# A change to a kernel

A Trainium2 kernel in Tile. Each change is traced through the code before it is run; then its result is given, and at the end why.

## The inputs

From the reference program:

~~~python
D_MODEL = 2048
BATCH = 1
SEQ = 512
DEPTH = 1
HEAD_DIM = 128
N_HEADS_A = D_MODEL // 256
N_KV_A = max(1, N_HEADS_A // 4)
N_HEADS_B = D_MODEL // 256
GRID_W = 64
NA_ROWS = 8
NA_COLS = 16
Q_BLOCK = 128
ROPE_THETA = 10000.0
ROPE_AXIS_DIM = HEAD_DIM // 2
D_FF = -(-(8 * D_MODEL) // (3 * 256)) * 256
NORM_EPS = 1e-6
IN_SPLITS = (
    N_HEADS_A * HEAD_DIM,
    N_KV_A * HEAD_DIM,
    N_KV_A * HEAD_DIM,
    N_HEADS_B * HEAD_DIM,
    N_HEADS_B * HEAD_DIM,
    N_HEADS_B * HEAD_DIM,
    D_MODEL,
    D_MODEL,
)
D_IN = sum(IN_SPLITS)
kernel_name = "hybrid_gqa_natten_gated_encoder_block"
_drawn_inputs = setup_inputs
def setup_inputs(seed: int = 0) -> dict:
    key = jax.random.key(seed)
    ks = jax.random.split(key, 20)
    f32 = jnp.float32
    D = D_MODEL
    def w(k, shape, fan_in):
        return jax.random.normal(k, shape, f32) * (fan_in ** -0.5)
    def gain(k, shape):
        return 1.0 + 0.05 * jax.random.normal(k, shape, f32)
    return {
        "x": jax.random.normal(ks[0], (BATCH, SEQ, D), f32),
        "c": jax.random.normal(ks[1], (BATCH, D), f32),
        "w_ada": w(ks[2], (DEPTH, D, 6 * D), D) * 0.5,
        "b_ada": 0.02 * jax.random.normal(ks[3], (DEPTH, 6 * D), f32),
        "norm1_w": gain(ks[4], (DEPTH, D)),
        "w_in": w(ks[5], (DEPTH, D, D_IN), D),
        "q_norm_w": gain(ks[6], (DEPTH, HEAD_DIM)),
        "k_norm_w": gain(ks[7], (DEPTH, HEAD_DIM)),
        "nat_rpb": 0.1 * jax.random.normal(ks[8], (DEPTH, N_HEADS_B, 2 * NA_ROWS - 1, 2 * NA_COLS - 1), f32),
        "w_oa": w(ks[9], (DEPTH, N_HEADS_A * HEAD_DIM, D), N_HEADS_A * HEAD_DIM),
        "w_ob": w(ks[10], (DEPTH, N_HEADS_B * HEAD_DIM, D), N_HEADS_B * HEAD_DIM),
        "w_out": w(ks[11], (DEPTH, D, D), D),
        "norm2_w": gain(ks[12], (DEPTH, D)),
        "w_ffn_gate": w(ks[13], (DEPTH, D, D_FF), D),
        "w_ffn_up": w(ks[14], (DEPTH, D, D_FF), D),
        "w_ffn_down": w(ks[15], (DEPTH, D_FF, D), D_FF),
        "final_w": gain(ks[16], (D,)),
    }
def setup_inputs(seed=0):
    import zlib
    import numpy as np
    out = dict(_drawn_inputs(seed))
    spreads = {}
    factors = {'b_ada': 3.074,
     'norm1_w': 8.0,
     'q_norm_w': 8.0,
     'k_norm_w': 8.0,
     'nat_rpb': 8.0,
     'norm2_w': 3.782}
    for name, (base, spread) in spreads.items():
        noise = np.random.default_rng([zlib.crc32(name.encode()), seed]).standard_normal(out[name].shape)
        drawn = base * np.exp(spread * noise) if base else spread * noise
        out[name] = __import__('jax').numpy.asarray(drawn.astype(out[name].dtype))
    for name, factor in factors.items():
        out[name] = (out[name] * factor).astype(out[name].dtype)
    return out
~~~

## The kernel

This version passes the check below. Parts that the changes do not touch are left out, as marked.

~~~python
import functools
import itertools
from contextlib import ExitStack
import numpy as np
import concourse.bass as bass
import concourse.tile as tile
from concourse import mybir
from concourse._compat import with_exitstack
from concourse.masks import make_identity
F32 = mybir.dt.float32
F32R = mybir.dt.float32r
AF = mybir.ActivationFunctionType
ALU = mybir.AluOpType
AX = mybir.AxisListType
P = 128
D = 2048
T = 512
NT = T // P
KT = D // P
HD = 128
GRID_W = 64
ROWS = T // GRID_W
WIN = 16
HALF = WIN // 2
DFF = 5632
FT = DFF // P
EPS = 1e-6
SCALE = HD ** -0.5
NEG = -1.0e30
QA, KA, VA, QB, KB, VB, GA, GB = 0, 1024, 1280, 1536, 2560, 3584, 4608, 6656
RPB_R, RPB_C = 2 * ROWS - 1, 2 * WIN - 1
TB_PAD = 240
TB_LEN = 945
TB_RUN = 720
def token_order(a):
    n, d = a.shape
    return np.ascontiguousarray(a.reshape(ROWS, GRID_W, d).transpose(1, 0, 2)).reshape(n, d)
def grid_order(a):
    n, d = a.shape
    return np.ascontiguousarray(a.reshape(GRID_W, ROWS, d).transpose(1, 0, 2)).reshape(n, d)
def rope_tables():
    t = np.arange(T)
    row = (t // GRID_W).astype(np.float32)
    col = (t % GRID_W).astype(np.float32)
    ax = HD // 2
    inv = (np.float32(10000.0) ** (-np.arange(0, ax, 2, dtype=np.float32) / np.float32(ax))).astype(np.float32)
    ang = np.concatenate([row[:, None] * inv[None], col[:, None] * inv[None]], axis=-1).astype(np.float32)
    cos = np.repeat(np.cos(ang).astype(np.float32), 2, axis=1)
    sin = np.repeat(np.sin(ang).astype(np.float32), 2, axis=1)
    sin[:, 0::2] *= -1.0
    both = np.concatenate([token_order(cos), token_order(sin)], axis=1)
    return np.ascontiguousarray(both.reshape(NT, P, 2 * HD).transpose(1, 0, 2)).reshape(P, NT * 2 * HD)
def window_masks():
    def block(i, b0, b1):
        m = np.full((P, (b1 - b0) * P), NEG, np.float32)
        for p in range(P):
            col = i * WIN + p // ROWS
            cs = min(max(col - HALF, 0), GRID_W - WIN)
            for kc in range((i + b0) * WIN, (i + b1) * WIN):
                if cs <= kc < cs + WIN:
                    o = (kc - (i + b0) * WIN) * ROWS
                    m[p, o:o + ROWS] = 0.0
        return m
    return np.concatenate([block(1, -1, 2), block(0, 0, 2), block(NT - 1, -1, 1)], axis=1)
@with_exitstack
def encoder_block(ctx: ExitStack, tc, xp, c, w_mod, w_gmod, b_ada, norm1_w, w_in, q_norm_w, k_norm_w, tb,
                  w_oa, w_ob, w_out, norm2_w, w_gate, w_up, w_down, final_w, rope, wmask, out):
    nc = tc.nc
    V, S, G = nc.vector, nc.scalar, nc.gpsimd
    const = ctx.enter_context(tc.tile_pool(name="const", bufs=1))
    small = ctx.enter_context(tc.tile_pool(name="small", bufs=4))
    ps = ctx.enter_context(tc.tile_pool(name="ps", bufs=1, space=bass.MemoryType.PSUM))
    edge = ctx.enter_context(tc.tile_pool(name="edge", bufs=1, side="right"))
    edge.tile([P, 56], F32, name="edge")
    wp = tc.alloc_tile_pool(name="wp", bufs=3, side="right")
    io = tc.alloc_tile_pool(name="io", bufs=3, side="right")
    wbufs = {"raw": 4, "w": 3, "pad": 0, "at": 0}
    def wtile(tag):
        at = wbufs["at"]
        return wp.tile([P, 1024 + wbufs["pad"]], F32R, tag=tag, name=tag, bufs=wbufs["w"])[:, at:at + 1024]
    dram = ctx.enter_context(tc.tile_pool(name="dram", bufs=1, space=bass.MemoryType.DRAM))
    def bank(tag):
        return ps.tile([P, 512], F32, tag=tag, name=tag, bufs={"mm": 4, "S": 2, "T": 1, "Y": 1}[tag])
    const.tile([P, 88], F32, name="left_edge")
    ident = const.tile([P, P], F32, name="ident")
    make_identity(nc, ident)
    ones = const.tile([P, P], F32, name="ones")
    V.memset(ones, 1.0)
    ones_r = const.tile([P, P], F32R, name="ones_r")
    V.tensor_copy(ones_r, ones)
    def split(hi, lo, src, eng=V):
        ins = S.activation(hi, src, AF.Copy)
        if wbufs.get("pin"):
            tc.keep_in_program_order(ins)
        eng.tensor_sub(lo, src, hi)
    def pair(pool, tag, width, bufs):
        return (pool.tile([P, width], F32R, tag=tag + "h", name=tag + "h", bufs=bufs),
                pool.tile([P, width], F32R, tag=tag + "l", name=tag + "l", bufs=bufs))
    def mm3(o, lh, ll, rh, rl, start, stop, **kw):
        nc.tensor.matmul(o, lh, rh, start=start, stop=False, **kw)
        nc.tensor.matmul(o, lh, rl, start=False, stop=False, **kw)
        nc.tensor.matmul(o, ll, rh, start=False, stop=stop, **kw)
    def unit(w, k0, nk, c0, ncol, buf=()):
        pool, tag, bufs = buf or (wp, "raw", wbufs["raw"])
        raw = pool.tile([P, 1024], F32, tag=tag, name=tag, bufs=bufs)
        r3 = raw[:, :nk * ncol].rearrange("p (k n) -> p k n", k=nk)
        nc.sync.dma_start(r3, w[k0 * P:(k0 + nk) * P, c0:c0 + ncol].rearrange("(k p) n -> p k n", p=P))
        return raw[:, :nk * ncol], r3
    def wsplit(w, k0, nk, c0, ncol, eng=V):
        raw, _ = unit(w, k0, nk, c0, ncol)
        hi, lo = wtile("whi"), wtile("wlo")
        split(hi[:, :nk * ncol], lo[:, :nk * ncol], raw, eng)
        v = lambda t: t[:, :nk * ncol].rearrange("p (k n) -> p k n", k=nk)
        return v(hi), v(lo)
    bg = []
    later = []
    between = []
    def step():
        if between:
            (between.pop(0) or (lambda: None))()
    def pump():
        while later:
            later.pop(0)()
        if bg:
            try:
                next(bg[0])
            except StopIteration:
                bg.pop(0)
                pump()
    def form1(ws, c0, g, xs, banks, evac, eng=V):
        nk = 8 // g
        n = len(xs)
        for k0 in range(0, n, nk):
# ... lines 134 to 143 left out
        for wi, bs in enumerate(banks):
            for j in range(g):
                evac(wi, j, bs[j])
    def form2(w, c0, xs, evac, r0=0, eng=V, tiles=range(NT), tags=("mm",) * NT):
        n = len(xs)
        banks = {i: bank(t) for i, t in zip(tiles, tags)}
        for k0 in range(0, n, 2):
# ... lines 151 to 161 left out
    def rsqrt_mean(ssq, n, width):
        ms = small.tile([P, 24], F32, tag="ms", name="ms")[:, :width]
        r = small.tile([P, 24], F32, tag="rr", name="rr")[:, :width]
        t = small.tile([P, 24], F32, tag="rt", name="rt")[:, :width]
        V.tensor_scalar(ms, ssq, 1.0 / n, EPS, op0=ALU.mult, op1=ALU.add)
        S.activation(t, ms, AF.Sqrt)
        V.reciprocal(r, t)
        V.tensor_mul(t, r, r)
        V.tensor_mul(t, t, ms)
        V.tensor_scalar(t, t, -0.5, 1.5, op0=ALU.mult, op1=ALU.add)
        V.tensor_mul(r, r, t)
        return r
    def square(src, acc):
        junk = io.tile([P, 512], F32, tag="io", name="junk")
        S.activation(junk, src, AF.Square, accum_out=acc)
    def row_rstd(acc):
        ssq = small.tile([P, 1], F32, tag="ssq", name="ssq")
        V.reduce_sum(ssq, acc, axis=AX.X)
        return rsqrt_mean(ssq, D, 1)
    p_h = tc.alloc_tile_pool(name="p_h", bufs=1, side="left")
    p_cb = tc.alloc_tile_pool(name="p_cb", bufs=1, side="left")
    cb = p_cb.tile([P, D], F32, name="cb")
    p_q = tc.alloc_tile_pool(name="p_q", bufs=1, side="left")
    p_x = tc.alloc_tile_pool(name="p_x", bufs=1, side="right")
    vrow = io.tile([P, 512], F32, tag="io", name="vrow")[:112, :P]
    row = lambda ap: ap.rearrange("o (k p) -> (o k) p", p=P)
    crow = p_x.tile([1, D], F32, name="crow")
    nc.scalar.dma_start(crow, c)
    nc.scalar.dma_start(vrow[0:16], row(c))
    nc.scalar.dma_start(vrow[16:32], row(norm1_w))
    nc.scalar.dma_start(vrow[32:48], row(norm2_w))
    nc.scalar.dma_start(vrow[48:80], row(b_ada[:, 0:2 * D]))
    nc.scalar.dma_start(vrow[80:112], row(b_ada[:, 3 * D:5 * D]))
    vps = bank("Y")
    nc.tensor.transpose(vps[:, :112], vrow, ident[:112, :112])
    vec = const.tile([P, 112], F32, name="vec")
    V.tensor_copy(vec, vps[:, :112])
    cact = const.tile([P, KT], F32, name="cact")
    S.activation(cact, vec[:, 0:16], AF.Silu)
    n1, n2 = vec[:, 16:32], vec[:, 32:48]
    b_sh1, b_sc1, b_sh2, b_sc2 = (vec[:, 48 + 16 * i:64 + 16 * i] for i in range(4))
    s1 = const.tile([P, KT], F32, name="s1")
    t1 = const.tile([P, KT], F32, name="t1")
    s2 = const.tile([P, KT], F32, name="s2")
    t2 = const.tile([P, KT], F32, name="t2")
    for b_s in (b_sc1, b_sc2):
        V.tensor_scalar(b_s, b_s, 1.0, None, op0=ALU.add)
    abuf = []
    def gate_sums(g, q, acc):
        G.memset(acc, 0.0)
        col = (2 + 3 * g) * D + q * 512
        nc.sync.dma_start(acc[0:1, :], b_ada[:, col:col + 512])
        for k0 in range(0, KT, 2):
            _, r3 = unit(w_gmod, k0, 2, g * D + q * 512, 512, abuf)
            for e in range(2):
                tc.keep_in_program_order(V.scalar_tensor_tensor(
                    acc, r3[:, e], cact[:, k0 + e:k0 + e + 1], acc, op0=ALU.mult, op1=ALU.add))
            yield
    def gate_row(dst, q, acc, tag):
        hi, lo = (io.tile([P, 512], F32R, tag="io", name="ada_s") for _ in range(2))
        split(hi, lo, acc)
        y = bank(tag)
        nc.tensor.matmul(y, ones_r, hi, start=True, stop=False)
        nc.tensor.matmul(y, ones_r, lo, start=False, stop=True)
        o = io.tile([P, 512], F32, tag="io", name="ada_o")
        S.activation(o[0:1, :], y[0:1, :], AF.Copy)
        nc.sync.dma_start(dst[q], o[0:1, :])
    def gate1(q):
        acc = io.tile([P, 512], F32, tag="acc", name="acc", bufs=2)
        yield from gate_sums(0, q, acc)
        yield
        yield
        gate_row(g1_d, q, acc, "Y")
        yield
    def c_rows(cb, crow):
        for q in range(4):
            b = bank("S")
            nc.tensor.matmul(b, ones[0:1, :], crow[:, q * 512:(q + 1) * 512], start=True, stop=True)
            S.activation(cb[:, q * 512:(q + 1) * 512], b, AF.Silu)
    def ada_mod(m, k, cb, to, pool, tag, bufs):
        s, b_s, nw, t, b_t = to
        y = small.tile([P, 2, 2], F32, tag="mod", name="mod")
        for j in range(2):
            r0 = (2 * m + 1 - j) * D + k * P
            for e in range(2):
                es = slice(e * 1024, (e + 1) * 1024)
                raw = pool.tile([P, 1024], F32, tag=tag, name="araw", bufs=bufs)
                nc.sync.dma_start(raw, w_mod[r0:r0 + P, es])
                tc.keep_in_program_order(V.scalar_tensor_tensor(
                    raw, raw, 1.0, cb[:, es], op0=ALU.mult, op1=ALU.mult, accum_out=y[:, e, j:j + 1]))
                if j == 0 or e == 0:
                    yield
        with tc.high_priority():
            z = small.tile([P, 2], F32, tag="modz", name="modz")
            V.tensor_add(z, y[:, 0], y[:, 1])
            V.scalar_tensor_tensor(s[:, k:k + 1], z[:, 0:1], b_s[:, k:k + 1], nw[:, k:k + 1], op0=ALU.add, op1=ALU.mult)
            V.tensor_add(t[:, k:k + 1], z[:, 1:2], b_t[:, k:k + 1])
        yield
    def rows(dst, src):
        for q in range(4):
            nc.sync.dma_start(dst[:, q * 512:(q + 1) * 512], src[q].partition_broadcast(P).rearrange("p o d -> p (o d)"))
    st = lambda dt: p_q.tile([P, 512], dt, tag="st", name="st", bufs=2 * NT)
    q_acc = [st(F32) for _ in range(NT)]
    rp = p_q.tile([P, NT, 2, HD], F32, name="rp")
    xplace = {(i, q): f"h{8 + 2 * q + i // 2}{'hl'[i % 2]}" for i in range(NT) for q in range(3)}
    xt = [[p_h.tile([P, 512], F32, tag=xplace[i, q], name=f"xt{i}{q}") if q < 3 else
           p_x.tile([P, 512], F32, name=f"xt{i}{q}") for q in range(4)] for i in range(NT)]
    c_rows(cb, crow)
    ssq4 = small.tile([P, NT], F32, tag="ssq4", name="ssq4", bufs=1)
    mv = small.tile([P, NT, 2], F32, tag="mv", name="mv", bufs=1)
    sq = small.tile([P, NT, 2], F32, tag="sq", name="sq", bufs=1)
    for i in range(NT):
        bn = small.tile([P, 2, 6], F32, tag="bn", name="bn")
        for q in (2, 0, 3, 1):
            nc.sync.dma_start(xt[i][q], xp[i * P:(i + 1) * P, q * 512:(q + 1) * 512])
            if q < 2:
                square(xt[i][q], sq[:, i, q:q + 1])
            else:
                V.bn_stats(bn[:, q - 2], xt[i][q])
        V.bn_aggr(mv[:, i], bn)
    V.tensor_mul(ssq4, mv[:, :, 0], mv[:, :, 0])
    V.tensor_add(ssq4, ssq4, mv[:, :, 1])
    V.scalar_tensor_tensor(ssq4, ssq4, 1024.0, sq[:, :, 0], op0=ALU.mult, op1=ALU.add)
    V.tensor_add(ssq4, ssq4, sq[:, :, 1])
    r4 = rsqrt_mean(ssq4, D, NT)
    def scale_x(q):
        for i in range(NT):
            if q == 0 or i % 2:
                S.activation(xt[i][q], xt[i][q], AF.Copy, scale=r4[:, i:i + 1])
            else:
                V.tensor_scalar(xt[i][q], xt[i][q], r4[:, i:i + 1], None, op0=ALU.mult)
    scale_x(0)
    hT = []
    sg_a = [dram.tile([P, T], F32, name=f"sga{j}") for j in range(KT)]
    sg_b = [dram.tile([P, T], F32, name=f"sgb{j}") for j in range(KT)]
    keep = {GA + 512 * n: sg_a[4 * n:4 * n + 4] for n in range(4)}
    accs = {QA: q_acc} | {c0: [p_x.tile([P, T], F32, name=f"acc{c0}_{j}") for j in range(4)] for c0 in keep}
    EARLY, MID, LATE = (0, 1, 2, 4, 8, 12, 16), (0, 2, 4, 8, 12, 16), (0, 4, 8, 12, 16)
    kv_b = [bank("mm") for _ in range(NT)]
    turn = itertools.cycle("SST")
    def ada1(k):
        for _ in ada_mod(0, k, cb, (s1, b_sc1, n1, t1, b_sh1), p_x, "araw", 4):
            pass
    def h_tile(k):
        with tc.high_priority():
            tp = bank("Y")
            for i in range(NT):
                nc.tensor.transpose(tp[:, i * P:(i + 1) * P], xt[i][k // 4][:, k % 4 * P:(k % 4 + 1) * P], ident)
            hf = io.tile([P, T], F32, tag="io", name="hf")
            S.activation(hf, tp, AF.Identity, scale=s1[:, k:k + 1], bias=t1[:, k:k + 1])
            hT.append(pair(p_h, f"h{k}", T, 1))
            split(*hT[k], hf)
    kv = []
    for k in range(KT):
        if k % 2 == 0:
            whi, wlo = wsplit(w_in, k, 2, KA, 512)
        if k == 0:
            ada1(0)
        if k % 4 == 1 and k < 13:
            scale_x(k // 4 + 1)
        h_tile(k)
        if k == 0:
            ada1(1)
        for i in range(NT):
            sl = slice(i * P, (i + 1) * P)
            mm3(kv_b[i], hT[k][0][:, sl], hT[k][1][:, sl], whi[:, k % 2], wlo[:, k % 2], k == 0, k == KT - 1)
# ... lines 328 to 331 left out
        for c0, acc in accs.items():
            ends = {QA: EARLY, GA: MID}.get(c0, LATE)
            if k + 1 not in ends:
                continue
            a0 = ends[ends.index(k + 1) - 1]
            ws = {}
            for k0 in range(a0, k + 1, 2):
                m = min(2, k + 1 - k0)
                hi, lo = wsplit(w_in, k0, m, c0, 512)
                ws.update({k0 + e: (hi[:, e], lo[:, e]) for e in range(m)})
            for i in range(4):
                sl = slice(i * P, (i + 1) * P)
                b = bank(next(turn))
                for kk in range(a0, k + 1):
                    (wh, wl), (hh, hl) = ws[kk], hT[kk]
                    if c0 == QA:
                        mm3(b, hh[:, sl], hl[:, sl], wh, wl, kk == a0, kk == k)
                    else:
                        mm3(b, wh[:, sl], wl[:, sl], hh, hl, kk == a0, kk == k)
                if a0 == 0:
                    S.activation(acc[i], b, AF.Copy)
                else:
                    V.tensor_add(acc[i], acc[i], b)
                if k == KT - 1 and c0 in keep:
                    nc.sync.dma_start(keep[c0][i], acc[i])
        if k + 2 < KT:
            ada1(k + 2)
    p_x.release()
    def keep_gate(dst):
        def evac(w, j, b):
            o = io.tile([P, T], F32, tag="go", name="go", bufs=2)
            V.tensor_copy(o, b)
            nc.sync.dma_start(dst[j], o)
        return evac
    def gates(dst, base, j0, j1, eng=V):
        for j in range(j0, j1, 2):
            form1([w_in], base + j * P, 2, hT, [[bank("mm"), bank("mm")]], keep_gate(dst[j:]), eng)
    p_a = tc.alloc_tile_pool(name="p_a", bufs=1, side="right")
    nc.sync.dma_start(rp, rope.rearrange("p (i s d) -> p i s d", i=NT, s=2))
    nw = {}
    for nm, w in (("q", q_norm_w), ("k", k_norm_w)):
        nw[nm] = p_q.tile([P, HD], F32, name=f"nw{nm}")
        nc.sync.dma_start(nw[nm], w.partition_broadcast(P).rearrange("p o d -> p (o d)"))
    def head_ssq(src, nh, acc):
        for h in range(nh):
            junk = io.tile([P, 512], F32, tag="io", name="junk")[:, :HD]
            S.activation(junk, src[:, h * HD:(h + 1) * HD], AF.Square, accum_out=acc[:, h:h + 1])
    def norm_rope(src, nh, i, r, w, dst):
# ... lines 380 to 382 left out
        a, b, rot = (p_a.tile([P, 512], F32, tag="rt", name="rt", bufs=3) for _ in range(3))
# ... lines 384 to 390 left out
        tp = bank("T")
        for h in range(nh):
            nc.tensor.transpose(tp[:, h * P:(h + 1) * P], a[:, h * HD:(h + 1) * HD], ident)
        hi, lo = (d.rearrange("p (h t) -> p h t", h=nh)[:, :, i * P:(i + 1) * P] for d in dst)
        split(hi, lo, h3(tp))
    kT = pair(p_a, "k", 2 * T, 1)
    def rstds(srcs, nh):
        ssq = small.tile([P, 16], F32, tag="ssq16", name="ssq16")[:, :NT * nh]
        for i, src in enumerate(srcs):
            head_ssq(src, nh, ssq[:, nh * i:nh * i + nh])
        r = rsqrt_mean(ssq, HD, NT * nh)
        return [r[:, nh * i:nh * i + nh] for i in range(NT)]
# ... lines 403 to 409 left out
    q1 = [p_a.tile([P, 512], F32, tag="q1", name="q1", bufs=NT) for _ in range(NT)]
# ... lines 411 to 417 left out
    y_d = [dram.tile([P, T], F32, name=f"y{h}") for h in range(16)]
    def keep_y(h, yb):
        o = io.tile([P, T], F32, tag="y", name="yo", bufs=2)
        S.activation(o, yb, AF.Copy)
        nc.scalar.dma_start(y_d[h], o)
    def softmax(pool, src, scale, w, bufs=2):
        mx = small.tile([P, 1], F32, tag="mx", name="mx")
        V.reduce_max(mx, src, axis=AX.X)
        V.tensor_scalar(mx, mx, -scale, None, op0=ALU.mult)
        e = pool.tile([P, 512], F32, tag="e", name="e", bufs=bufs)[:, :w]
        sm = small.tile([P, 1], F32, tag="sm", name="sm")
        S.activation(e, src, AF.Exp, bias=mx, scale=scale, accum_out=sm)
        rs = small.tile([P, 1], F32, tag="rs", name="rs")
# ... lines 431 to 469 left out
    g1_d = [dram.tile([1, 512], F32, name=f"g1d{q}") for q in range(4)]
    g2_d = [dram.tile([1, 512], F32, name=f"g2d{q}") for q in range(4)]
    p_ar = tc.alloc_tile_pool(name="p_ar", bufs=1, side="right")
# ... lines 473 to 476 left out
    p_b = tc.alloc_tile_pool(name="p_b", bufs=1, side="right")
    msk = p_b.tile([P, 7 * P], F32, name="msk")
    nc.sync.dma_start(msk, wmask)
    KR = [(0, 2), (0, 3), (1, 4), (2, 4)]
    MS = [3 * P, 0, 0, 5 * P]
    def bias_of(h):
        raw = p_b.tile([P, 768], F32, tag="braw", name="braw", bufs=1)[:, :TB_RUN]
# ... lines 484 to 486 left out
        bm = p_b.tile([P, 7 * P], F32, tag="bm", name="bm", bufs=2)
# ... lines 488 to 494 left out
    def att_b(h, q, k, v, vs):
        bm = bias_of(h)
        pt = [t.rearrange("p (k q) -> p k q", k=NT) for t in pair(p_b, "pt", NT * T, 1)]
        for i in range(NT):
# ... lines 499 to 504 left out
            s = p_b.tile([P, 384], F32, tag="sb", name="sb", bufs=2)[:, :w]
# ... lines 506 to 513 left out
        for n, kk in enumerate((1, 2, 0, 3)):
# ... lines 515 to 531 left out
    p_y = tc.alloc_tile_pool(name="p_y", bufs=1, side="right")
    yT = [pair(p_y, f"y{k}", T, 1) for k in range(KT)]
    for h in range(KT):
        yr = p_y.tile([P, T], F32, tag="yr", name="yr", bufs=2)
# ... lines 536 to 540 left out
    gpool = tc.alloc_tile_pool(name="gpool", bufs=1, side="left")
    gate = gpool.tile([P, D], F32, name="gate1")
    p_m = tc.alloc_tile_pool(name="p_m", bufs=1, side="left")
    mT = [pair(p_m, f"m{k}", T, 1) for k in range(KT)]
    def gated(src, dst):
        def evac(w, j, b):
            g = io.tile([P, T], F32, tag="io", name="g")
            nc.sync.dma_start(g, src[j])
            S.activation(g, g, AF.Sigmoid)
            o = p_y.tile([P, T], F32, tag="o", name="o", bufs=4)
            V.tensor_mul(o, g, b)
            dst.append(o)
        return evac
# ... lines 554 to 560 left out
    x2_d = dram.tile([P, NT, D], F32, name="x2d")
    sqp = [small.tile([P, 2, 4], F32, tag=f"sq{n}", name=f"sq{n}", bufs=1) for n in range(2)]
    sq2 = [sqp[i // 2][:, i % 2] for i in range(NT)]
    x2, n3, p_r, p_z = [], [], None, None
    def switch():
# ... lines 566 to 573 left out
        wp = tc.alloc_tile_pool(name="wf", bufs=1, side="right", reuse_waits="tile")
        io = tc.alloc_tile_pool(name="io2", bufs=3, side="right", reuse_waits="tile")
        wbufs.update(raw=5, w=5, pad=64)
        p_z = tc.alloc_tile_pool(name="p_z", bufs=1, side="right", reuse_waits="tile")
        p_r = tc.alloc_tile_pool(name="p_r", bufs=1, side="right", reuse_waits="tile")
        x2.extend(p_r.tile([P, D], F32, tag=f"x{i}", name=f"x{i}") for i in range(NT))
        n3.extend(p_r.tile([P, 512], F32, tag=f"n{i}", name=f"n{i}") for i in range(NT))
    def load_x():
        rows(gate, g1_d)
        for i in range(NT):
            nc.sync.dma_start(x2[i], xp[i * P:(i + 1) * P, :])
    between.extend((None, switch))
    between.extend((load_x,))
    def residual(cc, g, ssq, eng, keep=None):
        cs = slice(cc * 512, (cc + 1) * 512)
        def evac(i, b):
            o = io.tile([P, 512], F32, tag="io", name="ro")
            V.tensor_mul(o, b, g[:, cs])
            eng.tensor_add(x2[i][:, cs], x2[i][:, cs], o)
            if ssq:
                square(x2[i][:, cs], ssq[i][:, cc:cc + 1])
            if keep is not None:
                nc.sync.dma_start(keep[:, i, cs], x2[i][:, cs])
        return evac
    OTHER = ("S", "S", "T", "Y")
    for cc in range(3):
        form2(w_out, cc * 512, mT, residual(cc, gate, sq2, G, x2_d), tags=OTHER if cc % 2 else ("mm",) * NT)
    ORDER = (1, 2, 3, 5, 6, 7, 4)
    HALVES = ((1,), (2, 3), (5, 6), (7, 4)), ((1,), (2, 4), (5, 6), (7, 3))
    BANK = {1: "mm", 2: "mm", 3: "mm", 5: "mm", 6: "S", 7: "S", 4: "Y"}
    def form_pool(name, side):
        return tc.alloc_tile_pool(name=name, bufs=1, side=side, reuse_waits="tile")
    def half(t, n=2):
        return t.rearrange("p (a q n) -> p a q n", q=2, n=256) if n == 2 else t.rearrange("p (q n) -> p q n", q=2)
    def split7(parts, tiles, kinds):
        d = {}
        for (src, views), (hi, lo), rs in zip(parts, tiles, kinds):
            split(hi, lo, src)
            for r, v in zip(rs, views):
                d[r] = (v(hi), v(lo))
        return d
    def wforms(w, k0, c0):
# ... lines 616 to 619 left out
        (_, b11, b12), (r1, b21, b22) = rt
        ta = wp.tile([P, 1024], F32, tag="ta", name="ta", bufs=2)
        tb = wp.tile([P, 1024], F32, tag="tb", name="tb", bufs=1)
        t1, t2_ = (half(ta)[:, a] for a in range(2))
# ... lines 624 to 628 left out
        hl = [[wtile(t) for t in ("whi", "wlo")] for _ in range(4)]
# ... lines 630 to 634 left out
    def group7(wsrc, xs, order, dst):
# ... lines 636 to 648 left out
        with tc.high_priority():
            p1 = io.tile([P, 512], F32, tag="io", name="p1").rearrange("p (c n) -> p c n", c=2)
# ... lines 651 to 658 left out
    SU = KT // 4
    FU = FT // 4
    def raw_tile(name):
        return wp.tile([P, 1024], F32, tag="raw", name=name, bufs=wbufs["raw"])
    turn = itertools.cycle("SST")
    blk = lambda t: t.rearrange("p (q n) -> p q n", q=2)
    hx = {s: {} for s in range(SU)}
    eo = {}
    def h2_half(s, t, e, tiles):
        eo[s, t] = e
        for a in range(2):
# ... lines 670 to 682 left out
        for a, r, (hi, lo) in zip(range(2), ((1, 2), ("21", 4))[t], tiles):
            split(hi, lo, e[:, a * 512:(a + 1) * 512])
            hx[s][r] = (blk(hi), blk(lo))
    def normed(n):
        ssq = small.tile([P, 2], F32, tag="ssq2", name="ssq2")
        V.reduce_sum(ssq, sqp[n], axis=AX.X)
        r = rsqrt_mean(ssq, D, 2)
        for c0, c1 in ((0, 512), (512, 1536), (1536, D)):
# ... lines 691 to 698 left out
    def two(pool, tag):
        return [pool.tile([P, 512], F32R, tag=tag + t, name=tag + t) for t in "hl"]
    def last_group(pr):
        form2(w_out, 3 * 512, mT, lambda i, b: residual(3, gate, sq2, V if i % 2 else G, x2_d)(i, b), tiles=pr,
              tags=("mm", "mm") if pr[0] else ("S", "S"))
        normed(pr[0] // 2)
    def early(s):
        e = p_z.tile([P, 1024], F32, tag="ze", name="ze") if s == 0 else raw_tile("eo")
        h2_half(s, 0, e, [two(p_z, f"z{s}{a}") for a in range(2)])
    last_group((0, 1))
    wu = {}
    def w_units(s):
        wbufs["at"] = 16
        for e in range(2):
            wu[s, e] = wsplit(w_gate, 4 * s + 2 * e, 2, 0, 512)
# ... lines 714 to 719 left out
    xt2 = {(s, n): [f_a.tile([P, 1024], F32R, tag=f"x{s}{n}{t}", name=f"x{s}{n}{t}") for t in "hl"]
           for s in range(SU - 1) for n in (2, 3) if (s, n) != (2, 3)}
    def s_forms(s):
        e0, e1 = eo.pop((s, 0)), eo.pop((s, 1))
        a11, a12, a21, a22 = e0[:, :512], e0[:, 512:], e1[:, :512], e1[:, 512:]
        sa = wp.tile([P, 1024], F32, tag="ta", name="sa", bufs=2)
        sb = wp.tile([P, 1024], F32, tag="tb", name="sb", bufs=1)
# ... lines 727 to 730 left out
        for n, src, rs in ((2, sa, (5, 6)), (3, sb, (7, 3))):
            if (s, n) not in xt2:
                xt2[s, n] = [(f_a if s < SU - 1 else fb[0]).tile([P, 1024], F32R, tag=f"x{s}{n}{t}", name=f"x{s}{n}{t}")
# ... lines 734 to 739 left out
    def classical(s, t, part=(0, 1)):
        for f2 in part:
            for e in range(2):
                hi, lo = wu[s, e]
                xh, xl = hx[s][((1, 2), ("21", 4))[t][e]]
                for q in range(2):
                    for f in (2 * f2, 2 * f2 + 1):
                        fs = slice(f * P, (f + 1) * P)
                        first, last = (s, e, q, t) == (0, 0, 0, 0), (s, e, q) == (SU - 1, 1, 1)
                        mm3(banks[f][:, t * 256:(t + 1) * 256], hi[:, q, fs], lo[:, q, fs], xh[:, q], xl[:, q],
                            first, last, skip_group_check=True)
    def p21(s):
        if s < 2:
            t = f_a.tile([P, 1024], F32R, tag=f"x23{'hl'[s]}", name=f"p21{s}")
            return t[:, :512], t[:, 512:]
        at, wbufs["at"] = wbufs["at"], 0
        t = [wtile(t)[:, :512] for t in ("whi", "wlo")]
        wbufs["at"] = at
        return t
    def second(s):
        b = two(f_a, f"x{s}b") if s < SU - 1 else fb[1]
        h2_half(s, 1, raw_tile("eo"), [p21(s), b])
    def both(s):
        h2_half(s, 0, raw_tile("eo"), [two(f_a, f"x{s}{a}") for a in range(2)])
        if s == SU - 1:
            t = p_z.tile([P, 1024], F32R, tag="ze", name="z3")
            fb[1] = t[:, :512], t[:, 512:]
        second(s)
# ... lines 768 to 789 left out
    ff_d = [dram.tile([P, 2048], F32, name=f"ffd{n}") for n in range(FU)]
    c_p = form_pool("c", "right")
    def c_tile():
        c = c_p.tile([P, 2048], F32, tag="c", name="c", bufs=3)
        return c, c.rearrange("p (a t q n) -> p a t q n", a=2, t=2, q=2)
    pair0 = []
    def first_pair(s):
        if s == SU - 1:
            wbufs["at"] = 0
            raw = raw_tile("ffr")
            nc.sync.dma_start(raw, ff_d[0][:, :1024])
            pair0.extend((wtile("whi"), wtile("wlo")))
            split(*pair0, raw)
    def gated_out(n, cs):
        for a in range(2):
            sl = slice(a * 1024, (a + 1) * 1024)
            V.tensor_mul(cs[1][:, sl], cs[1][:, sl], cs[0][:, sl])
        nc.sync.dma_start(ff_d[n], cs[1])
# ... lines 808 to 831 left out
    def end_gate():
# ... lines 833 to 838 left out
        x2 = [p_c.tile([P, D], F32, name=f"xr{i}") for i in range(NT)]
        g2 = p_c.tile([P, D], F32, name="g2")
        p_fl = form_pool("p_fl", "left")
        abuf[:] = [wp, "ta", 2]
        acc = wp.tile([P, 1024], F32, tag="tb", name="acc2", bufs=1)
# ... lines 844 to 846 left out
    def gate2(q):
        gate_row(g2_d, q, acc2[q], "mm")
        nc.sync.dma_start(g2[:, q * 512:(q + 1) * 512], g2_d[q].partition_broadcast(P).rearrange("p o d -> p (o d)"))
    def merge(c, i):
        cs = slice(c * 1024, (c + 1) * 1024)
        t = wp.tile([P, 1024], F32, tag="ta", name="xs", bufs=2)
        nc.sync.dma_start(t, x2_d[:, i, cs])
        V.tensor_mul(x2[i][:, cs], x2[i][:, cs], g2[:, cs])
        V.tensor_add(x2[i][:, cs], x2[i][:, cs], t)
    class Tokens:
        def __init__(self, t):
            self.t = t
        def __getitem__(self, ix):
            t, c = divmod(ix[1].start // P, 2)
            return self.t[:, t, c * P:(c + 1) * P]
    class FF:
        def __init__(self, u0, n):
            self.u0, self.n, self.pairs = u0, n, {}
        def __len__(self):
            return 4 * self.n
        def pair(self, j):
            if j not in self.pairs and j == self.u0 == 0:
                self.pairs[0] = pair0
            if j not in self.pairs:
                n, a = divmod(j, 2)
                raw = raw_tile("ffr")
                nc.sync.dma_start(raw, ff_d[self.u0 + n][:, a * 1024:(a + 1) * 1024])
                pool, tag = (p_f, f"f{j}") if j < 9 and self.n > 1 else (p_fl, f"l{j}")
                hl = [pool.tile([P, 1024], F32R, tag=tag + t, name=tag + t) for t in "hl"]
                split(*hl, raw)
                self.pairs[j] = hl
            return self.pairs[j]
        def __getitem__(self, k):
            j, q = divmod(k, 2)
            return tuple(Tokens(half(t)[:, :, q]) for t in self.pair(j))
    f0 = 40
    wl = {}
    fw = []
    def last_w(j):
        cc, k = divmod(j, 2)
        raw, _ = unit(w_down, f0 + 2 * k, 2, cc * 512, 512)
        wl[cc, k] = [p_f.tile([P, 1024], F32R, tag=f"f{j}{t}", name=f"lw{j}{t}") for t in "hl"]
        split(*wl[cc, k], raw)
    def load_fw():
        for j, t in enumerate("hl"):
            w = p_f.tile([P, 1024], F32, tag=f"f8{t}", name=f"fw{j}")
            nc.sync.dma_start(w, final_w[j * 1024:(j + 1) * 1024].partition_broadcast(P))
            fw.append(w)
    def pin(on):
        wbufs["pin"] = on
    chunks = [FF(0, 5), FF(5, 5), FF(10, 1)]
# ... lines 898 to 915 left out
    sq3 = [small.tile([P, 4], F32, tag=f"sq3{i}", name=f"sq3{i}", bufs=1) for i in range(NT)]
    for i in range(NT):
        sl = slice(i * P, (i + 1) * P)
# ... lines 919 to 941 left out
def kernel(x, c, w_ada, b_ada, norm1_w, w_in, q_norm_w, k_norm_w, nat_rpb, w_oa, w_ob, w_out, norm2_w,
# ... lines 943 to 948 left out
    tb = np.zeros((nh, ROWS, TB_LEN), nat_rpb.dtype)
    for r in range(ROWS):
        tb[:, r, TB_PAD - 7 + r:TB_PAD - 7 + r + RPB_R * RPB_C] = flat
    tb = tb.reshape(nh * ROWS, TB_LEN)
    sh1, sc1, gm1, sh2, sc2, gm2 = np.split(np.asarray(w_ada[0]), 6, axis=1)
    arrays = {
        "xp": token_order(np.asarray(x)[0]), "c": f(c), "w_mod": f(np.concatenate([m.T for m in (sh1, sc1, sh2, sc2)])), "w_gmod": f(np.concatenate([gm1, gm2], axis=1)),
        "b_ada": f(b_ada),
        "norm1_w": f(norm1_w), "w_in": f(w_in[0]), "q_norm_w": f(q_norm_w), "k_norm_w": f(k_norm_w), "tb": tb,
        "w_oa": f(w_oa[0]), "w_ob": f(w_ob[0]), "w_out": f(w_out[0]), "norm2_w": f(norm2_w),
# ... lines 959 to 962 left out
    aps = {n: nc.dram_tensor(f"in_{n}", a.shape, mybir.dt.from_np(a.dtype), kind="ExternalInput").ap()
           for n, a in arrays.items()}
    out = nc.dram_tensor("out_0", (T, D), F32, kind="ExternalOutput").ap()
# ... lines 966 to 970 left out
~~~

## The check

Each version is built for the chip and then run in the instruction-level simulator with its race detector on. The run must end, and the outputs must be finite and agree with the reference within bounds. A version can fail by a data race, a semaphore race, a deadlock, NaN or inf, wrong values, a read of memory that it has not written, or a refusal by the build. The simulator fills memory that was never written with NaN and refuses most reads of bytes that still belong to an earlier tile. Tile gives a tile its slot at its first write; tiles of one tag take their slots in the order in which the code first writes them, while other ready work may be reordered; a deadlock over slots is found when the kernel is built.

## Change 1, to the kernel above

~~~diff
--- before.py
+++ after.py
@@ -63,8 +63,8 @@
         return m
     return np.concatenate([block(1, -1, 2), block(0, 0, 2), block(NT - 1, -1, 1)], axis=1)
 @with_exitstack
-def encoder_block(ctx: ExitStack, tc, xp, c, w_mod, w_gmod, b_ada, norm1_w, w_in, q_norm_w, k_norm_w, tb,
-                  w_oa, w_ob, w_out, norm2_w, w_gate, w_up, w_down, final_w, rope, wmask, out):
+def encoder_block(ctx: ExitStack, tc, xp, c, vrows, w_mod, w_gmod, b_ada, w_in, q_norm_w, k_norm_w, tb,
+                  w_oa, w_ob, w_out, w_gate, w_up, w_down, final_w, rope, wmask, out):
     nc = tc.nc
     V, S, G = nc.vector, nc.scalar, nc.gpsimd
     const = ctx.enter_context(tc.tile_pool(name="const", bufs=1))
@@ -112,6 +112,8 @@
         split(hi[:, :nk * ncol], lo[:, :nk * ncol], raw, eng)
         v = lambda t: t[:, :nk * ncol].rearrange("p (k n) -> p k n", k=nk)
         return v(hi), v(lo)
+    def raw_tile(name):
+        return wp.tile([P, 1024], F32, tag="raw", name=name, bufs=wbufs["raw"])
     bg = []
     later = []
     between = []
@@ -159,12 +161,14 @@
             pump()
         for i in tiles:
             evac(i, banks[i])
-    def rsqrt_mean(ssq, n, width):
+    def rsqrt_mean(ssq, n, width, beside=None):
         ms = small.tile([P, 24], F32, tag="ms", name="ms")[:, :width]
         r = small.tile([P, 24], F32, tag="rr", name="rr")[:, :width]
         t = small.tile([P, 24], F32, tag="rt", name="rt")[:, :width]
         V.tensor_scalar(ms, ssq, 1.0 / n, EPS, op0=ALU.mult, op1=ALU.add)
         S.activation(t, ms, AF.Sqrt)
+        if beside:
+            beside()
         V.reciprocal(r, t)
         V.tensor_mul(t, r, r)
         V.tensor_mul(t, t, ms)
@@ -173,7 +177,7 @@
         return r
     def square(src, acc):
         junk = io.tile([P, 512], F32, tag="io", name="junk")
-        S.activation(junk, src, AF.Square, accum_out=acc)
+        return S.activation(junk, src, AF.Square, accum_out=acc)
     def row_rstd(acc):
         ssq = small.tile([P, 1], F32, tag="ssq", name="ssq")
         V.reduce_sum(ssq, acc, axis=AX.X)
@@ -183,21 +187,34 @@
     cb = p_cb.tile([P, D], F32, name="cb")
     p_q = tc.alloc_tile_pool(name="p_q", bufs=1, side="left")
     p_x = tc.alloc_tile_pool(name="p_x", bufs=1, side="right")
+    pin = tc.keep_in_program_order
+    st = lambda dt: p_q.tile([P, 512], dt, tag="st", name="st", bufs=2 * NT)
+    q_acc = [st(F32) for _ in range(NT)]
+    rp = p_q.tile([P, NT, 2, HD], F32, name="rp")
+    def h_pair(k, dt=F32R):
+        return p_h.tile([P, 1024], dt, tag=f"h{k}", name=f"h{k}" if dt == F32R else f"xt{k}")
+    xt = [[h_pair(8 + i, F32), p_x.tile([P, 1024], F32, name=f"xu{i}")] for i in range(NT)]
+    x_of = lambda i, q: xt[i][q // 2][:, q % 2 * 512:(q % 2 + 1) * 512]
+    for i in range(NT):
+        for e in (1, 0):
+            pin(nc.sync.dma_start(xt[i][e], xp[i * P:(i + 1) * P, e * 1024:(e + 1) * 1024]))
     vrow = io.tile([P, 512], F32, tag="io", name="vrow")[:112, :P]
-    row = lambda ap: ap.rearrange("o (k p) -> (o k) p", p=P)
-    crow = p_x.tile([1, D], F32, name="crow")
-    nc.scalar.dma_start(crow, c)
-    nc.scalar.dma_start(vrow[0:16], row(c))
-    nc.scalar.dma_start(vrow[16:32], row(norm1_w))
-    nc.scalar.dma_start(vrow[32:48], row(norm2_w))
-    nc.scalar.dma_start(vrow[48:80], row(b_ada[:, 0:2 * D]))
-    nc.scalar.dma_start(vrow[80:112], row(b_ada[:, 3 * D:5 * D]))
+    nc.scalar.dma_start(cb[0:1, :], c)
+    nc.scalar.dma_start(vrow, vrows)
+    warm = small.tile([P, 2], F32, tag="ssq", name="warm")
+    pin(S.activation(warm[:, 0:1], ones[:, 0:1], AF.Silu))
+    for q in range(4):
+        b = bank("mm")
+        qs = slice(q * 512, (q + 1) * 512)
+        nc.tensor.matmul(b, ones[0:1, :], cb[0:1, qs], start=True, stop=True)
+        pin(S.activation(cb[:, qs], b, AF.Silu))
     vps = bank("Y")
-    nc.tensor.transpose(vps[:, :112], vrow, ident[:112, :112])
+    pin(nc.tensor.transpose(vps[:, :112], vrow, ident[:112, :112]))
     vec = const.tile([P, 112], F32, name="vec")
     V.tensor_copy(vec, vps[:, :112])
     cact = const.tile([P, KT], F32, name="cact")
-    S.activation(cact, vec[:, 0:16], AF.Silu)
+    pin(S.activation(cact, vec[:, 0:16], AF.Silu))
+    pin(S.activation(warm[:, 1:2], ones[:, 0:1], AF.Sqrt))
     n1, n2 = vec[:, 16:32], vec[:, 32:48]
     b_sh1, b_sc1, b_sh2, b_sc2 = (vec[:, 48 + 16 * i:64 + 16 * i] for i in range(4))
     s1 = const.tile([P, KT], F32, name="s1")
@@ -233,12 +250,7 @@
         yield
         gate_row(g1_d, q, acc, "Y")
         yield
-    def c_rows(cb, crow):
-        for q in range(4):
-            b = bank("S")
-            nc.tensor.matmul(b, ones[0:1, :], crow[:, q * 512:(q + 1) * 512], start=True, stop=True)
-            S.activation(cb[:, q * 512:(q + 1) * 512], b, AF.Silu)
-    def ada_mod(m, k, cb, to, pool, tag, bufs):
+    def ada_mod(m, k, cb, to, pool, tag, bufs, mine=lambda ins: ins):
         s, b_s, nw, t, b_t = to
         y = small.tile([P, 2, 2], F32, tag="mod", name="mod")
         for j in range(2):
@@ -246,7 +258,7 @@
             for e in range(2):
                 es = slice(e * 1024, (e + 1) * 1024)
                 raw = pool.tile([P, 1024], F32, tag=tag, name="araw", bufs=bufs)
-                nc.sync.dma_start(raw, w_mod[r0:r0 + P, es])
+                mine(nc.sync.dma_start(raw, w_mod[r0:r0 + P, es]))
                 tc.keep_in_program_order(V.scalar_tensor_tensor(
                     raw, raw, 1.0, cb[:, es], op0=ALU.mult, op1=ALU.mult, accum_out=y[:, e, j:j + 1]))
                 if j == 0 or e == 0:
@@ -260,102 +272,145 @@
     def rows(dst, src):
         for q in range(4):
             nc.sync.dma_start(dst[:, q * 512:(q + 1) * 512], src[q].partition_broadcast(P).rearrange("p o d -> p (o d)"))
-    st = lambda dt: p_q.tile([P, 512], dt, tag="st", name="st", bufs=2 * NT)
-    q_acc = [st(F32) for _ in range(NT)]
-    rp = p_q.tile([P, NT, 2, HD], F32, name="rp")
-    xplace = {(i, q): f"h{8 + 2 * q + i // 2}{'hl'[i % 2]}" for i in range(NT) for q in range(3)}
-    xt = [[p_h.tile([P, 512], F32, tag=xplace[i, q], name=f"xt{i}{q}") if q < 3 else
-           p_x.tile([P, 512], F32, name=f"xt{i}{q}") for q in range(4)] for i in range(NT)]
-    c_rows(cb, crow)
     ssq4 = small.tile([P, NT], F32, tag="ssq4", name="ssq4", bufs=1)
-    mv = small.tile([P, NT, 2], F32, tag="mv", name="mv", bufs=1)
-    sq = small.tile([P, NT, 2], F32, tag="sq", name="sq", bufs=1)
+    mv = small.tile([P, NT - 1, 2], F32, tag="mv", name="mv", bufs=1)
+    sq = small.tile([P, NT + 1], F32, tag="sq", name="sq", bufs=1)
+    def square2(i, e, acc):
+        pin(S.activation(rp.rearrange("p i s d -> p (i s d)"), xt[i][e], AF.Square, accum_out=acc))
     for i in range(NT):
-        bn = small.tile([P, 2, 6], F32, tag="bn", name="bn")
-        for q in (2, 0, 3, 1):
-            nc.sync.dma_start(xt[i][q], xp[i * P:(i + 1) * P, q * 512:(q + 1) * 512])
-            if q < 2:
-                square(xt[i][q], sq[:, i, q:q + 1])
-            else:
-                V.bn_stats(bn[:, q - 2], xt[i][q])
-        V.bn_aggr(mv[:, i], bn)
-    V.tensor_mul(ssq4, mv[:, :, 0], mv[:, :, 0])
-    V.tensor_add(ssq4, ssq4, mv[:, :, 1])
-    V.scalar_tensor_tensor(ssq4, ssq4, 1024.0, sq[:, :, 0], op0=ALU.mult, op1=ALU.add)
-    V.tensor_add(ssq4, ssq4, sq[:, :, 1])
-    r4 = rsqrt_mean(ssq4, D, NT)
+        if i < NT - 1:
+            bn = small.tile([P, 2, 6], F32, tag="bn", name="bn")
+            for q in range(2):
+                pin(V.bn_stats(bn[:, q], x_of(i, 2 + q)))
+            V.bn_aggr(mv[:, i], bn)
+        else:
+            V.tensor_mul(ssq4[:, :i], mv[:, :, 0], mv[:, :, 0])
+            V.tensor_add(ssq4[:, :i], ssq4[:, :i], mv[:, :, 1])
+            square2(i, 1, ssq4[:, i:i + 1])
+        square2(i, 0, sq[:, i:i + 1])
+    V.scalar_tensor_tensor(ssq4[:, :NT - 1], ssq4[:, :NT - 1], 1024.0, sq[:, :NT - 1], op0=ALU.mult, op1=ALU.add)
+    V.tensor_add(ssq4[:, NT - 1:], ssq4[:, NT - 1:], sq[:, NT - 1:NT])
+    mods = itertools.chain.from_iterable(
+        ada_mod(0, k, cb, (s1, b_sc1, n1, t1, b_sh1), p_x, "araw", 4, pin if k == 0 else lambda ins: ins)
+        for k in range(KT))
+    def ada1(n):
+        for _ in range(n):
+            next(mods, None)
+    r4 = rsqrt_mean(ssq4, D, NT, lambda: ada1(1))
     def scale_x(q):
         for i in range(NT):
+            x, r = x_of(i, q), r4[:, i:i + 1]
             if q == 0 or i % 2:
-                S.activation(xt[i][q], xt[i][q], AF.Copy, scale=r4[:, i:i + 1])
+                pin(S.activation(x, x, AF.Copy, scale=r))
             else:
-                V.tensor_scalar(xt[i][q], xt[i][q], r4[:, i:i + 1], None, op0=ALU.mult)
+                pin(V.tensor_scalar(x, x, r, None, op0=ALU.mult))
     scale_x(0)
+    ada1(3)
     hT = []
     sg_a = [dram.tile([P, T], F32, name=f"sga{j}") for j in range(KT)]
     sg_b = [dram.tile([P, T], F32, name=f"sgb{j}") for j in range(KT)]
     keep = {GA + 512 * n: sg_a[4 * n:4 * n + 4] for n in range(4)}
     accs = {QA: q_acc} | {c0: [p_x.tile([P, T], F32, name=f"acc{c0}_{j}") for j in range(4)] for c0 in keep}
-    EARLY, MID, LATE = (0, 1, 2, 4, 8, 12, 16), (0, 2, 4, 8, 12, 16), (0, 4, 8, 12, 16)
     kv_b = [bank("mm") for _ in range(NT)]
     turn = itertools.cycle("SST")
-    def ada1(k):
-        for _ in ada_mod(0, k, cb, (s1, b_sc1, n1, t1, b_sh1), p_x, "araw", 4):
-            pass
     def h_tile(k):
-        with tc.high_priority():
-            tp = bank("Y")
-            for i in range(NT):
-                nc.tensor.transpose(tp[:, i * P:(i + 1) * P], xt[i][k // 4][:, k % 4 * P:(k % 4 + 1) * P], ident)
-            hf = io.tile([P, T], F32, tag="io", name="hf")
-            S.activation(hf, tp, AF.Identity, scale=s1[:, k:k + 1], bias=t1[:, k:k + 1])
-            hT.append(pair(p_h, f"h{k}", T, 1))
-            split(*hT[k], hf)
-    kv = []
-    for k in range(KT):
-        if k % 2 == 0:
-            whi, wlo = wsplit(w_in, k, 2, KA, 512)
-        if k == 0:
-            ada1(0)
-        if k % 4 == 1 and k < 13:
-            scale_x(k // 4 + 1)
-        h_tile(k)
-        if k == 0:
-            ada1(1)
+        tp = bank("Y")
+        for i in range(NT):
+            pin(nc.tensor.transpose(tp[:, i * P:(i + 1) * P], x_of(i, k // 4)[:, k % 4 * P:(k % 4 + 1) * P], ident))
+        h = h_pair(k)
+        hT.append((h[:, :T], h[:, T:]))
+        at = dict(scale=s1[:, k:k + 1], bias=t1[:, k:k + 1])
+        S.activation(h[:, :T], tp, AF.Identity, **at)
+        hf = io.tile([P, T], F32, tag="io", name="hf")
+        S.activation(hf, tp, AF.Identity, **at)
+        V.tensor_sub(h[:, T:], hf, h[:, :T])
+    kv, wkv = [], {}
+    def kv_w(k, n):
+        hi, lo = wsplit(w_in, k, n, KA, 512)
+        wkv.update({k + e: (hi[:, e], lo[:, e]) for e in range(n)})
+    def kv_mm(k):
         for i in range(NT):
             sl = slice(i * P, (i + 1) * P)
-            mm3(kv_b[i], hT[k][0][:, sl], hT[k][1][:, sl], whi[:, k % 2], wlo[:, k % 2], k == 0, k == KT - 1)
+            mm3(kv_b[i], hT[k][0][:, sl], hT[k][1][:, sl], *wkv[k], k == 0, k == KT - 1)
         if k == KT - 1:
             for i in range(NT):
                 kv.append(st(F32))
                 S.activation(kv[i], kv_b[i], AF.Copy)
-        for c0, acc in accs.items():
-            ends = {QA: EARLY, GA: MID}.get(c0, LATE)
-            if k + 1 not in ends:
-                continue
-            a0 = ends[ends.index(k + 1) - 1]
-            ws = {}
-            for k0 in range(a0, k + 1, 2):
-                m = min(2, k + 1 - k0)
-                hi, lo = wsplit(w_in, k0, m, c0, 512)
-                ws.update({k0 + e: (hi[:, e], lo[:, e]) for e in range(m)})
-            for i in range(4):
-                sl = slice(i * P, (i + 1) * P)
-                b = bank(next(turn))
-                for kk in range(a0, k + 1):
-                    (wh, wl), (hh, hl) = ws[kk], hT[kk]
-                    if c0 == QA:
-                        mm3(b, hh[:, sl], hl[:, sl], wh, wl, kk == a0, kk == k)
+    def block(c0, b, i, ws, ks, a0, k):
+        sl = slice(i * P, (i + 1) * P)
+        for kk in ks:
+            (wh, wl), (hh, hl) = ws[kk], hT[kk]
+            if c0 == QA:
+                mm3(b, hh[:, sl], hl[:, sl], wh, wl, kk == a0, kk == k)
+            else:
+                mm3(b, wh[:, sl], wl[:, sl], hh, hl, kk == a0, kk == k)
+    def group_w(c0, a0, k):
+        ws = {}
+        for k0 in range(a0, k + 1, 2):
+            m = min(2, k + 1 - k0)
+            hi, lo = wsplit(w_in, k0, m, c0, 512)
+            ws.update({k0 + e: (hi[:, e], lo[:, e]) for e in range(m)})
+        return ws
+    kq = raw_tile("kq")
+    pin(nc.sync.dma_start(kq.rearrange("p (e n) -> p e n", e=2),
+                          w_in[0:P, 0:2 * KA].rearrange("p (e n) -> p e n", e=2)[:, :, 0:512]))
+    kqw = [wtile(t) for t in ("whi", "wlo")]
+    split(*kqw, kq)
+    wq, wkv[0] = ([t[:, e * 512:(e + 1) * 512] for t in kqw] for e in range(2))
+    h_tile(0)
+    A, B = (QA, GA), (GA + 512, GA + 1024, GA + 1536)
+    stages = (
+        ((0,), ((A, 0, 0),), {n: 1 for n in (1, 3, 5, 7)}, {7: 1}),
+        ((1,), ((B, 0, 1),), {n: 1 for n in range(2, 12)}, {7: 2, 11: 3}),
+        ((2,), ((A, 1, 2),), {n: 1 for n in (1, 3, 5, 7)}, {4: 4}),
+        ((3,), ((B, 2, 3),), {n: 1 for n in (1, 3, 5, 7, 9, 11)}, {4: 5, 11: 6}),
+        ((4, 5), ((A, 3, 5),), {n: 1 for n in (1, 2, 4, 5, 6, 8)}, {7: 7}),
+        ((6, 7), ((B, 4, 7),), {n: 1 for n in range(1, 13)}, {4: 8, 9: 9}),
+        ((8, 9), ((A, 6, 9),), {n: 1 for n in range(1, 9)}, {3: 10, 7: 11}),
+        ((10, 11), ((B, 8, 11),), {n: 1 for n in range(1, 11)}, {4: 12, 9: 13}),
+        ((12, 13), ((A, 10, 13),), {}, {2: 14, 5: 15}),
+        ((14, 15), ((A, 14, 15), (B, 12, 15)), {}, {}),
+    )
+    scales = {(1, 1): 1, (3, 12): 2, (6, 4): 3}
+    for m, (ks, work, sums, tiles) in enumerate(stages):
+        ahead = []
+        if m == 1:
+            c0, a0, k = B[0], 0, 1
+            ws = group_w(c0, a0, k)
+            for i in range(3):
+                ahead.append(bank(next(turn)))
+                block(c0, ahead[i], i, ws, (0,), a0, k)
+        for k in ks:
+            if k % 2:
+                kv_w(k, min(2, KT - k))
+            kv_mm(k)
+        n = 0
+        for groups, a0, k in work:
+            for c0 in groups:
+                if m == 0:
+                    ws = {0: wq} if c0 == QA else group_w(c0, a0, k)
+                elif not (ahead and n == 0):
+                    ws = group_w(c0, a0, k)
+                for i in range(4):
+                    if n < len(ahead):
+                        b = ahead[n]
+                        block(c0, b, i, ws, (1,), a0, k)
                     else:
-                        mm3(b, wh[:, sl], wl[:, sl], hh, hl, kk == a0, kk == k)
-                if a0 == 0:
-                    S.activation(acc[i], b, AF.Copy)
-                else:
-                    V.tensor_add(acc[i], acc[i], b)
-                if k == KT - 1 and c0 in keep:
-                    nc.sync.dma_start(keep[c0][i], acc[i])
-        if k + 2 < KT:
-            ada1(k + 2)
+                        b = bank(next(turn))
+                        block(c0, b, i, ws, range(a0, k + 1), a0, k)
+                    acc = accs[c0][i]
+                    if a0 == 0:
+                        pin(S.activation(acc, b, AF.Copy))
+                    else:
+                        V.tensor_add(acc, acc, b)
+                    if k == KT - 1 and c0 in keep:
+                        nc.sync.dma_start(keep[c0][i], acc)
+                    n += 1
+                    ada1(sums.get(n, 0))
+                    if (m, n) in scales:
+                        scale_x(scales[m, n])
+                    if n in tiles:
+                        h_tile(tiles[n])
     p_x.release()
     def keep_gate(dst):
         def evac(w, j, b):
@@ -658,8 +713,6 @@
             V.tensor_sub(d21, d21, p[4])
     SU = KT // 4
     FU = FT // 4
-    def raw_tile(name):
-        return wp.tile([P, 1024], F32, tag="raw", name=name, bufs=wbufs["raw"])
     turn = itertools.cycle("SST")
     blk = lambda t: t.rearrange("p (q n) -> p q n", q=2)
     hx = {s: {} for s in range(SU)}
@@ -951,11 +1004,13 @@
         tb[:, r, TB_PAD - 7 + r:TB_PAD - 7 + r + RPB_R * RPB_C] = flat
     tb = tb.reshape(nh * ROWS, TB_LEN)
     sh1, sc1, gm1, sh2, sc2, gm2 = np.split(np.asarray(w_ada[0]), 6, axis=1)
+    b = np.asarray(b_ada)
+    vrows = np.concatenate([np.asarray(a).reshape(-1, P) for a in (c, norm1_w, norm2_w, b[:, 0:2 * D], b[:, 3 * D:5 * D])])
     arrays = {
-        "xp": token_order(np.asarray(x)[0]), "c": f(c), "w_mod": f(np.concatenate([m.T for m in (sh1, sc1, sh2, sc2)])), "w_gmod": f(np.concatenate([gm1, gm2], axis=1)),
+        "xp": token_order(np.asarray(x)[0]), "c": f(c), "vrows": vrows, "w_mod": f(np.concatenate([m.T for m in (sh1, sc1, sh2, sc2)])), "w_gmod": f(np.concatenate([gm1, gm2], axis=1)),
         "b_ada": f(b_ada),
-        "norm1_w": f(norm1_w), "w_in": f(w_in[0]), "q_norm_w": f(q_norm_w), "k_norm_w": f(k_norm_w), "tb": tb,
-        "w_oa": f(w_oa[0]), "w_ob": f(w_ob[0]), "w_out": f(w_out[0]), "norm2_w": f(norm2_w),
+        "w_in": f(w_in[0]), "q_norm_w": f(q_norm_w), "k_norm_w": f(k_norm_w), "tb": tb,
+        "w_oa": f(w_oa[0]), "w_ob": f(w_ob[0]), "w_out": f(w_out[0]),
         "w_gate": f(w_ffn_gate[0]), "w_up": f(w_ffn_up[0]), "w_down": f(w_ffn_down[0]), "final_w": f(final_w),
         "rope": rope_tables(), "wmask": window_masks(),
     }
~~~

### Trace

1. Hunks in order.
- Signature: `vrows` enters, `norm1_w` and `norm2_w` leave.
- `raw_tile` moves up (wp tag "raw").
- `rsqrt_mean` gains `beside`; `square` returns its instruction.
- Prologue: `pin`; `h_pair` with tags `h{k}` of 1024; x loads into `h8`..`h11` and `xu0`..`xu3`; `c` into `cb[0:1]`; one `vrows` DMA; `warm` in tag "ssq"; the c broadcast in "mm" banks.
- `c_rows` goes and `ada_mod` gains `mine`.
- Statistics: `mv` and `sq` change shape, and `square2` dumps into `rp`.
- Projection: `mods`, `h_tile`, `kv_w`, `kv_mm`, `block`, `group_w`, `kq` and a `stages` table over tags whi/wlo (3), "Y", "S", "T", "mm".
- Host: `vrows` is built and enters the arrays, and `norm1_w` and `norm2_w` leave them.

2. Host side. The rows are c 16, norm1 16, norm2 16, b[0:2D] 32 and b[3D:5D] 32, 112 in all. They match `vec[:, 0:16]`, `n1`, `n2` and the four `b_` slices from 48. The printed `arrays` order (xp, c, vrows, w_mod, w_gmod, b_ada, w_in, ...) equals the new signature. The call itself is left out.

3. Space. p_h was 32 tags of 2 KiB and is now 16 of 4 KiB: 64 KiB both ways. p_x was crow 8 + xt 8 + accs 32 + araw 16 = 64 KiB; it is now xu 16 + accs 32 + araw 16 = 64 KiB. `warm` makes the "ssq" slot 8 bytes instead of 4, inside one padded unit of 32. `mv` (24 bytes) and `sq` (20) shrink. No growth.

4. Broadcast of c. Does the Silu overwrite `cb[0:1, qs]` before the matmul has read it? `matmul(b, ones[0:1, :], cb[0:1, qs])` precedes `S.activation(cb[:, qs], b, AF.Silu)`, which also depends on `b`, so the read comes first. Operands start at partition 0, K=1, N=512, one bank each. The four "mm" banks are free before `kv_b` is first written.

5. Statistics. For i=0..2, `bn_stats` covers columns 1024-2047 and the square covers 0-1023 into `sq[:, i]`. For i=3, `ssq4[:, 3:4]` gets the upper square and `sq[:, 3]` the lower. `ssq4[:, :3]*1024 + sq[:, :3]` is the sum of squares because mean²+var is over 1024 elements; column 3 is a plain add. `sq` column 4 is unwritten and unread. `rp` viewed as [P, 1024] fits the junk output, and the later `dma_start(rp, rope...)` is a tracked rewrite. That holds.

6. Modulation counter. One `ada_mod` yields four times (j0e0, j0e1, j1e0, end), so tile k needs 4(k+1) calls. Before `h_tile(0)`: 1+3=4, exactly enough. Stage 0 at n=7: 8, needs 8, and `ada1` runs before `h_tile`. Stage 1: n=7 gives 14 (needs 12), n=11 gives 18 (16). Stage 2, n=4: 20 (20). Stage 3: n=4 is 24 (24), n=11 is 28 (28). Stage 4, n=7: 33 (32). Stage 5: 38 (36), 43 (40). Stage 6: 49 (44), 53 (48). Stage 7: 58 (52), 63 (56); it ends at 64, so tiles 14 and 15 are covered. No `s1` or `t1` column is read unwritten.

7. Scaling. `scale_x(1)` at (1,1) precedes `h_tile(4)` in stage 2; `scale_x(2)` at (3,12), reached since 3 groups × 4 = 12, precedes tile 8; `scale_x(3)` at (6,4) precedes tile 12 in stage 7. Each column quarter is scaled once.

8. Does `h_pair(8)` overwrite x data still needed? `xt[i][0]` holds q=0,1, last read by `h_tile(7)` in stage 4. `h_tile(8)` is written in stage 5 and reads q=2 from `xu`. Tag order is xt then h, so the slot is free by then.

9. K coverage. A: 0; 1-2; 3-5; 6-9; 10-13; 14-15. B: 0-1; 2-3; 4-7; 8-11; 12-15. Each of 0..15 occurs once, and every stage's h tiles were made in an earlier stage. `wkv`: `kq` supplies 0 (columns 0..511 for QA and 1024..1535 for KA), then pairs (1,2), (3,4), ..., (13,14) and 15 alone. `wq, wkv[0]` unpack as [hi, lo] lists and fit `mm3`. Only a0==0 copies; later groups add. The DMA to `keep` fires at k=15 only.

10. Weight slots, three per tag. Stage 1: B0's weights, then kv (1,2), then GA+1024 and GA+1536; kv (1,2) is held to stage 2. Two more slots serve, B0's being free once its group ends. Stage 3: kv (3,4) is held until `kv_mm(4)` in stage 4, while three groups each take one slot. Would the third group need the held slot? Under strict rotation it would, and `kv_mm(4)` comes later. Slots come from a free pool, though, and the first group's slot is free by then: one held plus two in use is three. Stage 4: kv (5,6) held plus two for (3,5), three. Stages 5 to 8 are the same, each group's pair freed before the next. Stage 9: kv 15 is spent at once. Program order always has a slot.

11. Banks. Stage 0 takes eight from "SST", ending S,S, so `ahead` gets T,S,S: exactly one T and two S. `block(..., (0,), 0, 1)` opens with start true and no stop, and the second call with kk=1 closes it. Between them only `kv_b` banks and the other `ahead` banks are written, each a bank of its own, so no other start clears those bits. n=3 takes T after `ahead[0]` is copied out. "Y" is held by one h tile at a time.

12. `h_tile` arithmetic. hi is `Identity` of `tp` rounded to F32R, hf the same in F32, lo = hf − hi: same values as the old split. The two ScalarE reads share a bank with no other engine once the transposes are done; Tile orders them.

13. Names. `def pin(on)` later rebinds `pin` in the same function. Could a closure call the wrong one? `scale_x`, `square2`, `h_tile` and `mods` all finish before `p_x.release()`, and `kv_mm` does not use it. `raw_tile` reads `wp` when called, so it follows a later rebinding. Printed code no longer uses `row`, `crow`, `c_rows`, `EARLY` or `xplace`; left-out lines cannot be checked. hT items become slices, indexed as `wtile` results already are.

14. Pins follow code order on each queue and code order is feasible, so they add no cycle. The riskiest access is the stage 3 third weight group beside the held `wkv[4]`; slot allocation from the free pool, with group one's last `block` already issued, closes it. The exact counts at tiles 1 and 6 close by `ada1(sums.get(n, 0))` standing ahead of `h_tile`; those at tiles 0, 4 and 5 are reached by earlier calls. The version is expected to pass.

Verdict before the run: it passes the check (chance of passing: 83 in 100).

### Result

The version passed the check. It also gave the right result on a Trainium2 chip.

## Why change 1 passed

A near version read memory that it had not written, or went out of bounds:

~~~text
RuntimeError: Attempt to read data for sbuf tensor t1_145 (id: 28) accessed memory that's uninitialized
~~~

From that version to this one:

~~~diff
--- before.py
+++ after.py
@@ -361,5 +361,5 @@
     A, B = (QA, GA), (GA + 512, GA + 1024, GA + 1536)
     stages = (
-        ((0,), ((A, 0, 0),), {2: 1, 4: 1, 6: 1, 7: 1}, {5: 1}),
+        ((0,), ((A, 0, 0),), {n: 1 for n in (1, 3, 5, 7)}, {7: 1}),
         ((1,), ((B, 0, 1),), {n: 1 for n in range(2, 12)}, {7: 2, 11: 3}),
         ((2,), ((A, 1, 2),), {n: 1 for n in (1, 3, 5, 7)}, {4: 4}),
~~~

`h_tile(k)` reads `s1[:, k:k + 1]` and `t1[:, k:k + 1]`. Both columns are written only in the last segment of the k-th `ada_mod` generator. Each generator yields four times, so tile k needs 4(k+1) `next(mods)` calls issued in code before it.

`rsqrt_mean(..., lambda: ada1(1))` and `ada1(3)` supply 4, which is exactly enough for tile 0. In stage 0 the passing table adds one call at n = 1, 3, 5 and 7, giving 8. `ada1(sums.get(n, 0))` stands ahead of `if n in tiles`, so `h_tile(1)` at n=7 finds column 1 written. Tiles 4, 5 and 6 are equally tight, at 20, 24 and 28.

The near version had sums at 2, 4, 6, 7 and tile 1 at n=5. Only the calls at n=2 and n=4 came first, a total of 6 where 8 are needed. The second generator had not reached its `V.tensor_add(t[:, k:k + 1], ...)`, so `h_tile(1)` read a column that nothing had written. The message names `t1_145` as uninitialized, which fits. It does not print the reading instruction, so the `Identity` activation of tile 1 is the likely reader.

The rule comes from the code and the message: a producer must be traced before its reader, since a dependency cannot point to a write the program issues later.

The trace in hindsight. Step 6 decided it. Its counts, redone, all agree: 4, 8, 14, 18, 20, 24, 28, 33, 38, 43, 49, 53, 58, 63, ending at 64.

Step 14 ranks the weight slots of stage 3 as the riskiest place. The near run shows that the modulation count was at least as fragile, and the trace had closed that count too.

The pass settles the doubts about weight slots (step 10), the bank left open across two `block` calls (step 11) and the left-out uses of removed names (step 13). Step 2 left the call in `kernel` unseen. Step 10 leaned on how slots are taken from the free pool.

To carry over. When a change drives a generator from a schedule table, count its yields against every consumer in the order the code runs, including whether the advance or the consumer comes first at the same index.
